# A change to a kernel

A Trainium2 kernel in raw Bass. Each change is traced through the code before it is run; then its result is given, and at the end why.

## The inputs

From the reference program:

~~~python
D_MODEL = 1024
BATCH = 1
SEQ = 256
DEPTH = 1
N_MEM = 256
GDN_HEADS = 4
GDN_DK = 128
GDN_DV = 128
GDN_CONV = 4
GDN_CHUNK = 64
DIFF_HEADS = 4
DIFF_DQK = 64
DIFF_DV = 2 * DIFF_DQK
Q_BLOCK = 128
XA_HEADS = 4
XA_DH = D_MODEL // XA_HEADS
N_EXPERTS = 32
TOP_K = 4
D_FF = D_MODEL
SWIGLU_ALPHA = 1.702
SWIGLU_LIMIT = 7.0
MOE_BLOCK = 128
LN_EPS = 1e-5
RMS_EPS = 1e-6
DEEPNORM_ALPHA = (2 * DEPTH) ** 0.25
DEEPNORM_BETA = (8 * DEPTH) ** -0.25
GDN_QK_W = GDN_HEADS * GDN_DK
GDN_V_W = GDN_HEADS * GDN_DV
DIFF_QK_W = DIFF_HEADS * 2 * DIFF_DQK
DIFF_V_W = DIFF_HEADS * DIFF_DV
MIX_WIDTH = GDN_V_W + DIFF_V_W
IN_SIZES = (GDN_QK_W, GDN_QK_W, GDN_V_W, GDN_V_W, GDN_HEADS, GDN_HEADS, DIFF_QK_W, DIFF_QK_W, DIFF_V_W)
IN_COLS = sum(IN_SIZES)
kernel_name = 'hybrid_gdn_diffattn_memxattn_moe_deepnorm'
~~~

The reference program's inputs, by name, type and shape:

~~~text
x: float32 [1, 256, 1024]
mem: float32 [1, 256, 1024]
w_in: float32 [1, 1024, 3592]
gdn_conv_w: float32 [1, 4, 1, 1536]
gdn_a_log: float32 [1, 4]
gdn_dt_bias: float32 [1, 4]
gdn_norm_w: float32 [1, 128]
diff_lq1: float32 [1, 64]
diff_lk1: float32 [1, 64]
diff_lq2: float32 [1, 64]
diff_lk2: float32 [1, 64]
diff_norm_w: float32 [1, 128]
w_out: float32 [1, 1024, 1024]
ln1_g: float32 [1, 1024]
ln1_b: float32 [1, 1024]
xa_wq: float32 [1, 1024, 1024]
xa_wk: float32 [1, 1024, 1024]
xa_wv: float32 [1, 1024, 1024]
xa_wo: float32 [1, 1024, 1024]
ln2_g: float32 [1, 1024]
ln2_b: float32 [1, 1024]
router_w: float32 [1, 1024, 32]
router_b: float32 [1, 32]
exp_w_gate: float32 [1, 32, 1024, 1024]
exp_b_gate: float32 [1, 32, 1024]
exp_w_up: float32 [1, 32, 1024, 1024]
exp_b_up: float32 [1, 32, 1024]
exp_w_down: float32 [1, 32, 1024, 1024]
exp_b_down: float32 [1, 32, 1024]
ln3_g: float32 [1, 1024]
ln3_b: float32 [1, 1024]
~~~

## The kernel

This version passes the check below. Parts that the changes do not touch are left out, as marked.

~~~python
from contextlib import ExitStack
import numpy as np
import concourse.bass as bass
from concourse import mybir
F32 = mybir.dt.float32
I32 = mybir.dt.int32
ALU = mybir.AluOpType
ACT = mybir.ActivationFunctionType
AX_X = mybir.AxisListType.X
P = 128
D_MODEL = 1024
SEQ = 256
TB = SEQ // P
KC = D_MODEL // P
HALF = D_MODEL // 2
# ... lines 16 to 19 left out
HEADS = 4
GDN_DK = 128
# ... lines 22 to 24 left out
PAIRS = TB * HEADS
# ... lines 26 to 30 left out
N_EXPERTS = 32
# ... lines 32 to 39 left out
K_ID, K_IOTA, K_UT, K_US, K_ONE, K_CM, K_SOLVE = 0, 128, 192, 320, 448, 576, 960
# ... lines 41 to 49 left out
    last = light.pop()
# ... lines 51 to 56 left out
    return np.array(order + [last])
def constants():
# ... lines 59 to 65 stand in the diff
    future = np.where(c > r, NEG, 0.0)
    out[:, K_CM:K_CM + P] = future
# ... lines 68 to 79 left out
    out[:, K_SOLVE + S_BLOCK:K_SOLVE + S_BLOCK + 4] = r // 32 == np.arange(4)[None, :]
    return out
# ... lines 82 to 89 stand in the diff
    u += [("M32", "A"), ("X32", "D"), ("km0", "A"), ("M64", "A"), ("sc0_0", "D"), ("sc0_1", "D"), ("X64", "D")]
    u += [("km1", "A"), ("sc1_0", "D"), ("sc1_1", "D"), ("aT0", "A")]
    u += [("U0", "A"), ("U1", "A"), ("WT", "A"), ("sc2_0", "D"), ("sc2_1", "D"), ("S", "A"), ("O0", "A"), ("aT1", "A")]
    u += [("WS", "D"), ("sc3_0", "D"), ("sc3_1", "D"), ("km2", "A"), ("aT2", "A"), ("O1", "A")]
    u += [("km3", "A"), ("aT3", "A"), ("vm0", "A"), ("OD0", "A"), ("OD1", "A"), ("vm1", "A")]
# ... lines 95 to 110 stand in the diff
    return UNIT_AT[name] % 8
def before_in_bank(name):
    return LAST_USE[name] if name in LAST_USE else UNITS[UNIT_AT[name] - 8][0]
def emptied(name):
    at = UNIT_AT[name]
    engine = UNITS[at][1]
    return engine, sum(e == engine for _, e in UNITS[:at + 1])
# ... lines 118 to 133 left out
def trunk_kernel(nc, d, out):
    ctx = ExitStack()
    with ctx:
        def sb(name, cols, dt=F32, rows=P):
            return ctx.enter_context(nc.sbuf_tensor(name, [rows, cols], dt))
        def sem(name):
            return ctx.enter_context(nc.semaphore(name))
# ... lines 141 to 166 left out
        xT = xT_mem[:, :].rearrange("p (k t) -> p k t", k=KC)
        mem3 = mem_mem[:, :].rearrange("p (b n) -> p b n", b=TB)
        memT = memT_mem[:, :].rearrange("p (k t) -> p k t", k=KC)
        cin = conv_in[:, :].rearrange("p (c t) -> p c t", c=CONV_CHUNKS)
        cout = conv_out[:, :].rearrange("p (c t) -> p c t", c=CONV_CHUNKS)
        qn, kn, vT = cout[:, 0:4, :], cout[:, 4:8, :], cout[:, 8:12, :]
        def pairs(mem, at, n=PAIRS):
            return mem[:, at:at + n * P].rearrange("p (g s) -> p g s", g=n)
        Dm, DT, L = pairs(conv_in, 0), pairs(conv_in, 1024), pairs(conv_in, 2048)
        X, XT, u_sb = Dm, DT, L
# ... lines 177 to 183 stand in the diff
        dqk3 = dqk[:, :].rearrange("p (k t) -> p k t", k=KC)
        dv3 = dv[:, :].rearrange("p (b n) -> p b n", b=TB)
        km3 = km[:, :].rearrange("p (k t) -> p k t", k=KC)
        vm3 = vm[:, :].rearrange("p (b n) -> p b n", b=TB)
        dp = [vm[:, 768 * i:768 * (i + 1)].rearrange("p (c n) -> p c n", c=2) for i in range(2)]
        aT = xT_mem[:, 0:4 * 384].rearrange("p (h n) -> p h n", h=4)
        o_flat = m1_mem
# ... lines 191 to 194 left out
        ident = kst[:, K_ID:K_ID + P]
        upper = kst[:, K_UT:K_UT + P]
        strict = kst[:, K_US:K_US + P]
        ones = kst[:, K_ONE:K_ONE + P]
# ... lines 199 to 206 left out
        products = conv_out[:, 1024:1280]
# ... lines 208 to 220 left out
        g_log = take(8)
        gcum = take(8)
        eg = take(8)
        begs = take(8)
        tails = take(8)
# ... lines 226 to 244 left out
        eps_rms = take(1)
# ... lines 246 to 248 left out
        M, G, pos = (take(64) for _ in range(3))
        assert at[0] <= 704
        LOW_HIGH = [(slice(64 * i, 64 * i + 32), slice(64 * i + 32, 64 * i + 64)) for i in range(2)]
        def row_b(v, n, k):
            return v.unsqueeze(2).broadcast_to([P, n, k])
# ... lines 254 to 274 left out
        xgT = conv_in[:, 2304:2560].rearrange("p (v h u s) -> p v h u s", v=2, h=2, u=2)
        gselT = conv_in[:, 2560:2816]
        gpad = conv_in[:, 2816:3072].rearrange("p (b c e) -> p b c e", b=TB, c=2)
        gsel = conv_in[:, 2816:3072].rearrange("p (b c s) -> p b c s", b=TB, c=4)
        gsel_rows = conv_in[:, 2816:3072].rearrange("p (b s) -> p b s", b=TB)
        y_sb = tail_mem[:, 0:512]
        ebias = tail_mem[:, 512:1024].rearrange("p (w n) -> p w n", w=2)
# ... lines 282 to 288 stand in the diff
        banks = [ctx.enter_context(nc.psum_tensor(f"bank{i}", [P, 512], F32)) for i in range(8)]
        def bank(name):
            return banks[bank_at(name)]
        acc = [[bank(f"acc{2 * b + h}") for h in range(2)] for b in range(TB)]
        gu_bank, xgT_bank = bank("xg0"), bank("xgT0")
        guT_bank = y_bank = bank("etab")
        xg_bank = gselT_bank = bank("cum")
        unit_filled = sem("unit_filled")
        act_emptied = sem("act_emptied")
        dve_emptied = sem("dve_emptied")
        ring_full = [sem(f"ring_full{s}") for s in range(SLOTS)]
        odd_full = [sem(f"odd_full{role}") for role in range(6)]
# ... lines 301 to 307 stand in the diff
        ld_ln = sem("ld_ln")
        y_zero = sem("y_zero")
        alpha_ready = sem("alpha_ready")
        ld_rt, ld_bias, ld_bdown = sem("ld_rt"), sem("ld_bias"), sem("ld_bdown")
# ... lines 312 to 315 left out
        conv_ready = sem("conv_ready")
        silu_ready = sem("silu_ready")
# ... lines 318 to 324 stand in the diff
        eps_set = sem("eps_set")
        var_in, var_out = sem("var_in"), sem("var_out")
# ... lines 327 to 335 left out
        ln_ready = sem("ln_ready")
# ... lines 337 to 359 left out
        def wait_emptied(eng, name):
            engine, count = emptied(name)
            eng.wait_ge(act_emptied if engine == "A" else dve_emptied, count)
# ... lines 363 to 373 stand in the diff
                    sp.dma_start(lam_raw[:, 64 * i:64 * i + 64], d[name][0:1, :].partition_broadcast(P)).then_inc(ld_vec, 16)
                for dst, name in ((gnw, "gdn_norm_w"), (dnw, "diff_norm_w")):
                    sp.dma_start(dst, d[name][0:1, :].partition_broadcast(P)).then_inc(ld_vec, 16)
                sp.dma_start(ln_mem[:, 0:N_SOLVE], d["consts"][:, K_SOLVE:K_RANK]).then_inc(ld_lev, 16)
                sp.dma_start(mem3, d["mem"][0].rearrange("(b p) n -> p b n", p=P)).then_inc(ld_mem, 16)
                sp.dma_start(rb, d["router_b"][0:1, :].partition_broadcast(P)).then_inc(ld_rt, 16)
            for i, (name, col, cols, half) in enumerate(ATTENTION_LOADS):
# ... lines 381 to 406 left out
            sp.wait_ge(unit_filled, UNIT_AT["xs3"] + 1)
# ... lines 408 to 410 left out
            sp.wait_ge(unit_filled, UNIT_AT["oT3"] + 1)
# ... lines 412 to 451 left out
            for h in range(2):
                cols = slice(h * HALF, (h + 1) * HALF)
                sp.wait_ge(out_ready, h + 1)
                sp.dma_start(out[0, 0:P, cols], x3[:, 0, cols]).then_inc(out_stored, 16)
# ... lines 456 to 461 stand in the diff
            pool.memset(minus_half, -0.5)
# ... lines 463 to 467 left out
            pool.affine_select(out=Dm, in_=Dm, pattern=[[0, PAIRS], [-1, P]], compare_op=ALU.is_gt, fill=0.0,
                               base=0, channel_multiplier=1).then_inc(dec_ready, 1)
            pool.wait_ge(dec_exp, 2)
            pool.affine_select(out=DT, in_=DT, pattern=[[0, PAIRS], [1, P]], compare_op=ALU.is_ge, fill=0.0,
                               base=0, channel_multiplier=-1).then_inc(dec_ready, 1)
            pool.wait_ge(lmat_ready, 2)
            pool.wait_ge(unit_filled, UNIT_AT["ktok1"] + 1)
# ... lines 475 to 489 left out
            pool.wait_ge(unit_filled, UNIT_AT["x1T3"] + 1)
# ... lines 491 to 498 left out
            root(8, rstd_fin[0])
# ... lines 500 to 511 stand in the diff
            act.dma_start(dt_b, d["gdn_dt_bias"][0:1, :].partition_broadcast(P)).then_inc(ld_gate, 16)
# ... lines 513 to 515 left out
            def filled(name):
                act.wait_ge(unit_filled, UNIT_AT[name] + 1)
                return bank(name)
            def empty(name, dst, src=None, func=ACT.Copy, **kw):
                ps = filled(name)
                act.activation(dst, ps[:, :] if src is None else src(ps), func, **kw).then_inc(act_emptied, 1)
            def as3(n):
                return lambda ps: ps[:, :].rearrange("p (g s) -> p g s", g=n)
            act.wait_ge(eps_set, 1)
            act.wait_ge(gate_step, 1)
            act.activation(sp_a, sp_a, ACT.Exp, scale=-1.0).then_inc(exp_ready, 1)
            act.activation(sp_b, sp_b, ACT.Exp, scale=-1.0).then_inc(exp_ready, 1)
            act.activation(a_log, a_log, ACT.Exp).then_inc(exp_ready, 1)
            act.wait_ge(exp_ready, 2)
            act.activation(sp_b, sp_b, ACT.Ln, bias=1.0).then_inc(exp_ready, 1)
# ... lines 531 to 539 left out
            empty("qk3", cin[:, 6:8, PAD:], as3(2))
            silu(2)
            empty("v0", cin[:, 8:10, PAD:], as3(2))
            silu(3)
            empty("v1", cin[:, 10:12, PAD:], as3(2))
            silu(4)
# ... lines 546 to 557 stand in the diff
            act.activation(eg, gcum, ACT.Exp).then_inc(exp_ready, 1)
            act.wait_ge(dec_in, 1)
            act.activation(tails[:, 0:4], tails[:, 0:4], ACT.Exp).then_inc(exp_ready, 1)
            act.wait_ge(qd_in, 1)
            act.activation(qd, qd, ACT.Exp).then_inc(qd_exp, 1)
            act.wait_ge(dec_in, 2)
            act.activation(Dm, Dm, ACT.Exp, scale=-1.0).then_inc(dec_exp, 1)
            act.wait_ge(dec_in, 3)
            act.activation(DT, DT, ACT.Exp).then_inc(dec_exp, 1)
# ... lines 567 to 578 left out
            def empty_T(name, i, dst, gains=None):
                ps = filled(f"{name}{i}")
                tok = slice((i // 2) * P, (i // 2 + 1) * P)
                if gains is None:
                    act.activation(dst[:, 4 * (i % 2):4 * (i % 2) + 4, tok], as3(4)(ps), ACT.Copy).then_inc(act_emptied, 1)
                    return
                for j in range(4):
                    k = 4 * (i % 2) + j
                    last = act.activation(dst[:, k, tok], ps[:, j * P:(j + 1) * P], ACT.Identity,
                                          scale=gains[0][:, k:k + 1], bias=gains[1][:, k:k + 1])
                last.then_inc(act_emptied, 1)
            def diff_exp(h, c):
                i = 2 * h + c
                act.wait_ge(sm_in, i + 1)
                for q, (a, b) in enumerate(((0, P), (P, 3 * P))):
                    act.activation(dp[h % 2][:, c, a:b], dp[h % 2][:, c, a:b], ACT.Exp, scale=DIFF_SCALE,
                                   bias=stat_nb[:, 4 * (h % 2) + 2 * c + q:4 * (h % 2) + 2 * c + q + 1],
# ... lines 596 to 598 left out
            def empty_head_out(name, dst, i, b, col):
# ... lines 600 to 603 left out
                act.activation(dst, ps[:, :], ACT.Copy).then_inc(act_emptied, 1)
# ... lines 605 to 609 left out
            last.then_inc(act_emptied, 1)
# ... lines 611 to 634 left out
            empty_vm(0)
            empty_head_out("OD0", od_sb[:, 0:512], 2, 0, 512)
# ... lines 637 to 645 stand in the diff
                empty_T("x1T", i, xT, (gcol1, bcol1))
            def cross_exp(h):
                act.wait_ge(xsm_in, h + 1)
                for b in range(TB):
                    act.activation(xp[:, h, b, :], bank(f"xs{h}")[:, b * 256:(b + 1) * 256], ACT.Exp, scale=XA_SCALE,
                                   bias=stat_nb[:, 2 * h + b:2 * h + b + 1],
# ... lines 652 to 667 left out
            for h in range(2):
                act.dma_start(y_sb[64 * h:64 * h + N_EXPERTS, :], d["exp_b_down"][0][:, h * HALF:(h + 1) * HALF]).then_inc(ld_bdown, 16)
            act.dma_start(router_w.rearrange("p (k e) -> p k e", k=KC),
# ... lines 671 to 677 stand in the diff
            empty_pT(2)
            empty_oT(0)
            empty_oT(1)
            empty_pT(3)
            empty_oT(2)
# ... lines 683 to 691 stand in the diff
            act.activation(expl, expl, ACT.Exp).then_inc(rt_exp, 1)
            empty("GT", gselT, lambda ps: ps[:, 0:256])
            def block_copies(n):
# ... lines 695 to 699 left out
                act.activation(hT, mg, ACT.Sigmoid, scale=SWIGLU_ALPHA).then_inc(sig_ready, 1)
# ... lines 701 to 706 left out
            def last_copies():
# ... lines 708 to 712 left out
                act.activation(hT, mg, ACT.Sigmoid, scale=SWIGLU_ALPHA).then_inc(sig_ready, 1)
# ... lines 714 to 727 left out
            for h in range(2):
                cols = slice(h * HALF, (h + 1) * HALF)
                act.wait_ge(out_ready, h + 3)
                act.dma_start(out[0, P:SEQ, cols], x3[:, 1, cols]).then_inc(out_stored, 16)
        @block.tensor
        def _(pe):
            def begin(name):
                u = UNIT_AT[name]
                if u >= 8:
                    wait_emptied(pe, before_in_bank(name))
                return bank(name)
            def need(*names):
                for name in names:
                    wait_emptied(pe, name)
# ... lines 742 to 749 left out
            def channel_major(name, w, chunks, src):
                ps = begin(name)
                for j, c in enumerate(chunks):
                    for k in range(KC):
                        last = pe.matmul(ps[:, j * SEQ:(j + 1) * SEQ], w(k)[:, c * P:(c + 1) * P], src[:, k, :],
                                         start=(k == 0), stop=(k == KC - 1))
                last.then_inc(unit_filled, 1)
            def token_major(name, srcT, b, w, col, parts=()):
                ps = begin(name)
                for k in range(KC):
                    if k in dict(parts):
                        need(dict(parts)[k])
# ... lines 762 to 778 stand in the diff
                if k < 3:
                    pe.wait_ge(ld_first[k], 16)
                else:
                    arrived(0)
                for i in range(4):
                    ps = begin(f"qk{i}") if k == 0 else bank(f"qk{i}")
                    pe.matmul(ps[:, 0:SEQ], w(k)[:, 2 * i * P:(2 * i + 1) * P], xT[:, k, :], start=(k == 0), stop=False)
# ... lines 786 to 816 left out
            for i in range(2):
                channel_major(f"v{i}", through(2, 3), (2 * i, 2 * i + 1), xT)
            used_up(2, "qk3")
            token_major("z0", xT, 0, through(2, 3), 512)
            pe.wait_ge(gate_step, 2)
# ... lines 822 to 841 stand in the diff
                w, c = through(7, 8), 2 * i + j
                for k in range(KC):
                    last = pe.matmul(ps[:, j * SEQ:(j + 1) * SEQ], w(k)[:, c * P:(c + 1) * P], memT[:, k, :],
                                     start=(k == 0), stop=(k == KC - 1))
                return last
            def km_unit(i):
                channel_major(f"km{i}", through(7, 8), (2 * i, 2 * i + 1), memT)
            def vm_unit(i):
                token_major(f"vm{i}", memT, i // 2, through(11, 12), (i % 2) * HALF)
            def per_head(name, product):
                ps = begin(name)
# ... lines 853 to 864 stand in the diff
                    per_head(f"{name}{b}", lambda o, h: pe.matmul(o, kn[:, h, tok], other[:, h, tok], start=True, stop=True))
            for b in range(TB):
                per_head(f"ktok{b}", lambda o, h: pe.transpose(o, kn[:, h, b * P:(b + 1) * P], ident))
            dqk_unit(1)
            for g in range(TB):
                pe.wait_ge(lmat_ready, g + 1)
                per_head(f"LT{g}", lambda o, h: pe.transpose(o, L[:, 4 * g + h, :], ident))
# ... lines 872 to 1016 left out
            channel_major("xq3", through(13, 14), (6, 7), xT)
            cross_scores(2)
# ... lines 1019 to 1030 stand in the diff
                for m in range(2):
                    for b in range(TB):
                        last = pe.transpose(ps[:, (2 * m + b) * P:(2 * m + b + 1) * P], xp[:, h, b, m * P:(m + 1) * P], ident)
                last.then_inc(unit_filled, 1)
            def cross_out(h):
                need(f"pT{h}")
# ... lines 1037 to 1056 left out
            pe.matmul(begin("rw")[:, 0:2 * N_EXPERTS], ones, router_sums, start=True, stop=True).then_inc(unit_filled, 1)
# ... lines 1058 to 1069 left out
            wo_steps(begin("wo2"), 2, range(0, 8)).then_inc(unit_filled, 1)
# ... lines 1071 to 1074 left out
            wo_steps(begin("wo1"), 1, range(0, 8)).then_inc(unit_filled, 1)
# ... lines 1076 to 1086 left out
            def begin_sum(i):
                pe.matmul(begin(f"acc{i}")[:, :], alpha_eye, x3[:, i // 2, (i % 2) * HALF:(i % 2 + 1) * HALF],
                          start=True, stop=False).then_inc(unit_filled, 1)
            need("rw", "x2T1")
            route(begin("rt0"), 0, range(0, 8)).then_inc(unit_filled, 1)
# ... lines 1092 to 1105 left out
            ps = begin("pos")
            pe.matmul(ps[:, 0:32], strict, M[:, 0:32], start=True, stop=True)
            pe.matmul(ps[:, 32:64], ones, M[:, 0:32], start=True, stop=False)
            pe.wait_ge(chosen, 2)
            pe.matmul(ps[:, 32:64], strict, M[:, 32:64], start=False, stop=True)
            pe.matmul(ps[0:32, 64:65], M[:, 0:32], ones[:, 0:1], start=True, stop=False)
# ... lines 1112 to 1121 stand in the diff
                        pe.wait_ge(ln_ready, normalised)
                    quarters = x3[:, b, :].rearrange("p (h c u v) -> p h u c v", h=2, u=2, v=2)
# ... lines 1124 to 1134 left out
            gather(begin("xg0"), 5).then_inc(unit_filled, 1)
            need("xg0")
            gathered_T(begin("xgT0")).then_inc(unit_filled, 1)
# ... lines 1138 to 1165 left out
            def work(n, p, odd, first=False, last_block=False):
# ... lines 1167 to 1197 left out
                if last_block:
# ... lines 1199 to 1203 left out
                    stay_busy(xgT_bank, 8)
                arrived(G1)
                arrived(U1)
                for k in range(4, KC):
# ... lines 1208 to 1213 stand in the diff
                    need("cum", "etab", "GT")
                    pe.sem_inc(gselT_done, 1)
# ... lines 1216 to 1267 left out
        def _(dve):
            tt, ts, stt = dve.tensor_tensor, dve.tensor_scalar, dve.scalar_tensor_tensor
            def filled(name):
                dve.wait_ge(unit_filled, UNIT_AT[name] + 1)
# ... lines 1272 to 1278 stand in the diff
            dve.wait_ge(ba_parted, 1)
            dve.tensor_copy(ba_parts, bank("ba")[:, 0:SEQ]).then_inc(ba_copied, 1)
            ps = filled("ba")
            dve.tensor_copy(ba, ps[:, SEQ:SEQ + 16]).then_inc(dve_emptied, 1)
            dve.tensor_copy(columns, filled("columns")[:, 0:80]).then_inc(dve_emptied, 1)
# ... lines 1284 to 1287 left out
            dve.wait_ge(ld_gate, 32)
# ... lines 1289 to 1291 left out
            stt(sp_b, sp_c, -1.0, sp_c, ALU.mult, ALU.max).then_inc(gate_step, 1)
# ... lines 1293 to 1296 left out
            tt(sp_c, sp_c, sp_b, ALU.add)
            dve.drain()
            dve.reciprocal(beta, beta)
            tt(s3[2], s3[2], a_log.unsqueeze(1).broadcast_to([P, 2, 4]), ALU.mult)
# ... lines 1301 to 1307 stand in the diff
            dve.wait_ge(pad_zero, 1)
            for j in range(6):
# ... lines 1310 to 1322 left out
            for i in range(2):
                tt(lam_raw[:, 128 * i:128 * i + 64], lam_raw[:, 128 * i:128 * i + 64], lam_raw[:, 128 * i + 64:128 * i + 128], ALU.mult)
# ... lines 1325 to 1328 left out
            dve.sem_inc(lam_in, 1)
            ts(dnw_keep[:, :], dnw, 1.0 - LAMBDA_INIT, None, ALU.mult)
# ... lines 1331 to 1343 stand in the diff
            ts(DT, diff, 0.0, None, ALU.min).then_inc(dec_in, 1)
            wait_emptied(dve, "z1")
# ... lines 1346 to 1355 stand in the diff
            dve.wait_ge(exp_ready, 6)
            tt(begs, beta, eg, ALU.mult)
            for g in range(TB):
                tt(vbeta[:, 4 * g:4 * g + 4, :], as3(filled(f"vtok{g}"), 4), row_b(beta[:, 4 * g:4 * g + 4], 4, P),
                   ALU.mult).then_inc(dve_emptied, 1)
            dve.wait_ge(dec_ready, 1)
            for g in range(TB):
# ... lines 1363 to 1367 left out
                dve.sem_inc(dve_emptied, 1)
                dve.sem_inc(lmat_ready, 1)
            dve.wait_ge(dec_ready, 2)
            for g in range(TB):
                tt(AT[:, 4 * g:4 * g + 4, :], as3(filled(f"KQ{g}"), 4), DT[:, 4 * g:4 * g + 4, :], ALU.mult).then_inc(dve_emptied, 1)
            ps = as3(filled("ktok0"), 4)
            tt(ktail, ps, row_b(tails[:, 0:4], 4, P), ALU.mult)
            tt(kbg[:, 0:4, :], ps, row_b(begs[:, 0:4], 4, P), ALU.mult).then_inc(dve_emptied, 1)
            tt(kbg[:, 4:8, :], as3(filled("ktok1"), 4), row_b(begs[:, 4:8], 4, P), ALU.mult).then_inc(dve_emptied, 1)
# ... lines 1377 to 1401 left out
            def shifted(h, c):
                if h >= 2:
                    dve.wait_ge(unit_filled, UNIT_AT[f"aT{h - 2}"] + 1)
# ... lines 1405 to 1407 left out
                tt(p, ps[:, 0:384], causal, ALU.add).then_inc(dve_emptied, 1)
# ... lines 1409 to 1431 left out
            dve.sem_inc(dve_emptied, 1)
# ... lines 1433 to 1435 left out
            ts(XT[0:64, :, 64:128], ps[0:64, :].rearrange("p (g s) -> p g s", g=PAIRS), -1.0, None, ALU.mult).then_inc(dve_emptied, 1)
# ... lines 1437 to 1441 left out
            def mean_square(i):
                part = rs16[:, 4 * i:4 * i + 4]
                ts(part, part, 1.0 / P, RMS_EPS, ALU.mult, ALU.add).then_inc(var_in, 1)
# ... lines 1445 to 1458 left out
            tt(vnew, u_sb[:, 4:8, :], ps, ALU.subtract).then_inc(vnew_ready, 1)
            dve.drain()
            dve.sem_inc(dve_emptied, 1)
# ... lines 1462 to 1487 left out
            def residual(name, b, h, stats=bn3):
                part = x3[:, b, h * HALF:(h + 1) * HALF]
                stt(part, part, ALPHA, filled(name)[:, :], ALU.mult, ALU.add).then_inc(dve_emptied, 1)
                dve.drain()
                dve.bn_stats(stats[:, h, :], part)
            def empty_T(name, gains):
# ... lines 1494 to 1498 left out
                last.then_inc(dve_emptied, 1)
            for b in range(TB):
                dve.tensor_copy(xT[:, 4:8, b * P:(b + 1) * P], as3(filled(f"mixT{2 * b + 1}"), 4)).then_inc(dve_emptied, 1)
            for b in range(TB):
# ... lines 1503 to 1505 left out
                if b == 0:
                    dve.wait_ge(unit_filled, UNIT_AT["x1T1"] + 1)
# ... lines 1508 to 1511 left out
                    tt(x3[:, 0, :], x3[:, 0, :], ln_b, ALU.add).then_inc(ln_ready, 1)
            empty_T("x1T3", (gcol1, bcol1))
            def cross_probs(h):
                dve.wait_ge(xsm_exp, 2 * h + 2)
                dve.sem_inc(dve_emptied, 1)
                dve.reciprocal(stat_r[:, 2 * h:2 * h + 2], stat_l[:, 2 * h:2 * h + 2])
                dve.drain()
                tt(xp[:, h, :, :], xp[:, h, :, :], row_b(stat_r[:, 2 * h:2 * h + 2], 2, 256), ALU.mult).then_inc(xp_ready, 1)
# ... lines 1520 to 1528 left out
            ts(alpha_eye, ident, ALPHA, None, ALU.mult).then_inc(alpha_ready, 1)
# ... lines 1530 to 1542 left out
            dve.sem_inc(dve_emptied, 1)
# ... lines 1544 to 1550 left out
            def choose(b):
                top = top8[:, 8 * b:8 * b + 8]
                stt(l3[:, b, :], filled(f"rt{b}")[:, 0:N_EXPERTS], rstd_fin[b], rb, ALU.mult, ALU.add).then_inc(dve_emptied, 1)
# ... lines 1554 to 1560 left out
                ts(M3[:, b, :], M3[:, b, :], NEG, None, ALU.is_equal).then_inc(chosen, 1)
# ... lines 1562 to 1567 left out
            dve.wait_ge(unit_filled, UNIT_AT["x2T1"] + 1)
            stt(x3[:, 0, :], x3[:, 0, :], mv_fin[0][:, 0:1], ln_g, ALU.subtract, ALU.mult)
            dve.drain()
            stt(x3[:, 0, :], x3[:, 0, :], rstd_fin[0], ln_b, ALU.mult, ALU.add).then_inc(ln_ready, 1)
# ... lines 1572 to 1577 left out
            def finish_half(h):
                cols = slice(h * HALF, (h + 1) * HALF)
                stt(x3[:, 1, cols], x3[:, 1, cols], rstd_fin[1], ln_b[:, cols], ALU.mult, ALU.add).then_inc(ln_ready, 1)
            dve.wait_ge(unit_filled, UNIT_AT["x2T3"] + 1)
# ... lines 1582 to 1605 left out
            dve.sem_inc(dve_emptied, 1)
# ... lines 1607 to 1630 left out
            dve.sem_inc(dve_emptied, 1)
# ... lines 1632 to 1634 left out
            ts(erow, ps[0:1, 0:2 * TABLE], float(N_EXPERTS - 1), None, ALU.min).then_inc(dve_emptied, 1)
# ... lines 1636 to 1657 left out
            def block_vectors(n, e, last_block=False):
# ... lines 1659 to 1684 left out
                tt(hT, mu, hT, ALU.mult).then_inc(hT_ready, 1)
# ... lines 1686 to 1696 left out
            def centred(b, h, minus_mean):
                x, g, _ = halves(b, h)
                stt(x, acc[b][h][:, :], minus_mean, g, ALU.add, ALU.mult)
            def scaled(b, h):
                x, _, shift = halves(b, h)
                stt(x, x, rstd_fin[b], shift, ALU.mult, ALU.add).then_inc(out_ready, 1)
# ... lines 1703 to 1734 left out
def kernel(**inputs):
# ... lines 1736 to 1741 left out
    for name in _INS:
        a = _np.ascontiguousarray(inputs[name])
        arrays[f"in_{name}_dram"] = a
        args[name] = nc.dram_tensor(f"in_{name}_dram", a.shape, _mybir.dt.from_np(a.dtype), kind="ExternalInput").ap()
    a = constants()
    arrays["in_consts_dram"] = a
    args["consts"] = nc.dram_tensor("in_consts_dram", a.shape, _mybir.dt.from_np(a.dtype), kind="ExternalInput").ap()
# ... lines 1749 to 1752 left out
~~~

## The check

Each version is built for the chip and then run in the instruction-level simulator with its race detector on. The run must end, and the outputs must be finite and agree with the reference within bounds. A version can fail by a data race, a semaphore race, a deadlock, NaN or inf, wrong values, a read of memory that it has not written, or a refusal by the build. The simulator fills memory that was never written with NaN and refuses most reads of bytes that still belong to an earlier tile. The race detector takes semaphore waits and drains, with what follows from them, as order. Queue order serves between TensorE's matmuls and transposes, except in the row-tile case below; on another engine it does not order a compute instruction's write after an earlier compute instruction's read, whatever the distance. It also counts as data races, when nothing orders them, two engines on one PSUM bank and 32-partition quadrant, reads included; two matmuls from different row tiles of one tiling mode into one bank and quadrant; and two Pool instructions in which different Q7 cores both read or both write the same 16 partitions, the cores being counted from each operand's start partition. A wait on an engine's compute instruction covers its earlier compute instructions. Most reads of SBUF or PSUM bytes last written under another tensor's name are refused, padding included.

## Change 1, to the kernel above

~~~diff
--- before.py
+++ after.py
@@ -59,7 +59,6 @@
     r = np.arange(P)[:, None]
     c = np.arange(P)[None, :]
     out = np.zeros((P, K_END), np.float32)
-    out[:, K_ID:K_ID + P] = r == c
     out[:, K_UT:K_UT + P] = r <= c
     out[:, K_US:K_US + P] = r < c
     out[:, K_ONE:K_ONE + P] = 1.0
@@ -82,8 +81,8 @@
 def unit_table():
     u = [(f"xT{i}", "D") for i in (0, 2, 1, 3)] + [("qk0", "A"), ("ba", "D"), ("columns", "D")]
     u += [(f"qk{i}", "A") for i in range(1, 4)] + [(f"v{i}", "A") for i in range(2)]
-    u += [("z0", "A"), ("gcum", "D"), ("R0", "D"), ("R1", "D"), ("z1", "A")]
-    u += [(f"ss{i}", "A") for i in range(4)]
+    u += [("z0", "A"), ("gcum", "D"), ("R", "D")] + [(f"R{h}", "D") for h in range(4)] + [("z1", "A"), ("ss", "A")]
+    u += [(f"norm{i}", "D") for i in range(4)]
     u += [("dqk0", "A"), ("vtok0", "D"), ("vtok1", "D")]
     u += [("KK0", "D"), ("KK1", "D"), ("KQ0", "D"), ("KQ1", "D"), ("ktok0", "D"), ("ktok1", "D"), ("dqk1", "A")]
     u += [("LT0", "A"), ("LT1", "A"), ("dqk2", "A"), ("dqk3", "A"), ("dv0", "A"), ("dv1", "A")] + [(f"memT{i}", "A") for i in range(4)]
@@ -95,16 +94,16 @@
     u += [("mixT0", "A"), ("mixT1", "D"), ("mixT2", "A"), ("mixT3", "D")]
     u += [("h0", "D"), ("h1", "D"), ("h2", "D"), ("x1T0", "A"), ("x1T1", "A"), ("h3", "D"), ("x1T2", "A"), ("x1T3", "D")]
     u += [("xq0", "A"), ("xq1", "A"), ("xs0", "D"), ("xq2", "A"), ("xs1", "D"), ("xq3", "A"), ("xs2", "D")]
-    u += [("xs3", "D"), ("vm2", "A"), ("bT", "A"), ("pT0", "A"), ("pT1", "A"), ("vm3", "A"), ("pT2", "A"), ("oT0", "A")]
+    u += [("xs3", "D"), ("vm2", "A"), ("pT0", "A"), ("pT1", "A"), ("vm3", "A"), ("pT2", "A"), ("oT0", "A")]
     u += [("oT1", "A"), ("pT3", "A"), ("oT2", "A"), ("oT3", "A"), ("rw", "D")]
     u += [("wo0", "D"), ("wo2", "D"), ("x2T0", "A"), ("wo1", "D"), ("x2T2", "A"), ("x2T1", "A"), ("wo3", "D")]
-    u += [("rt0", "D"), ("x2T3", "A"), ("rt1", "D"), ("acc0", "kept"), ("pos", "D"), ("acc1", "kept"), ("xg0", "A")]
-    u += [("xgT0", "A"), ("cum", "D"), ("etab", "D"), ("acc2", "kept"), ("acc3", "kept"), ("GT", "A")]
+    u += [("rt0", "D"), ("x2T3", "A"), ("rt1", "D"), ("acc0", "kept"), ("pos", "D"), ("bT", "A"), ("xg0", "A")]
+    u += [("xgT0", "A"), ("cum", "D"), ("etab", "D"), ("acc1", "kept"), ("acc2", "kept"), ("acc3", "kept"), ("GT", "A")]
     return u
 UNITS = unit_table()
 UNIT_AT = {name: i for i, (name, _) in enumerate(UNITS)}
 N_UNITS = len(UNITS)
-LAST_USE = {"xgT0": "pos", "cum": "rt1", "etab": "x2T3", "GT": "etab", "acc2": "wo3", "acc3": "rt0"}
+LAST_USE = {"xgT0": "pos", "cum": "rt1", "etab": "x2T3", "GT": "etab", "bT": "x2T1", "acc1": "bT", "acc2": "wo3", "acc3": "rt0"}
 def bank_at(name):
     while name in LAST_USE:
         name = LAST_USE[name]
@@ -177,7 +176,10 @@
         wT, S_sb = pairs(conv_in, 0, 4), pairs(conv_in, 512, 4)
         LT, M1, AT, kbg, vbeta = pairs(lt_mem, 0), pairs(m1_mem, 0), pairs(at_mem, 0), pairs(kv_mem, 0), pairs(kv_mem, 1024)
         ktail, qd = pairs(tail_mem, 0, 4), pairs(tail_mem, 512, 4)
-        gB, diff, vnew = M1, LT, pairs(lt_mem, 0, 4)
+        diff, vnew = LT, pairs(lt_mem, 0, 4)
+        gB = m1_mem[:, 0:256].rearrange("p (g s) -> p g s", g=PAIRS)
+        gcum_rows = m1_mem[:, 256:512]
+        first_row = at_mem[:, 0:P]
         sq_mem = kv_mem
         sq = sq_mem.rearrange("p (c t) -> p c t", c=8)
         sz3 = sz[:, :].rearrange("p (b n) -> p b n", b=TB)
@@ -282,7 +284,8 @@
         hT = kst[:, K_UT:K_UT + 256].rearrange("p (j f s) -> p j f s", j=4, f=2)
         selw = kst[:, K_CM + P:K_CM + P + TB * CAP].rearrange("p (b s) -> p b s", b=TB)
         alpha_eye = kst[:, K_CM:K_CM + P]
-        bias_raw = m1_mem[0:2 * N_EXPERTS, :].rearrange("p (w c j) -> p w j c", w=2, j=4)
+        bias_rows = conv_in[0:2 * N_EXPERTS, 1024:2048]
+        bias_raw = bias_rows.rearrange("p (w c j) -> p w j c", w=2, j=4)
         T_P, T_E, T_CUM, T_ORDER, T_LAST = 0, TABLE, 2 * TABLE, 2 * TABLE + N_EXPERTS, 2 * TABLE + 2 * N_EXPERTS
         def last_block_number(eng):
             return eng.value_load(itab[0:1, T_LAST:T_LAST + 1], min_val=N_EXPERTS - 1, max_val=MAX_BLOCKS - 1)
@@ -301,7 +304,8 @@
         ring_used = sem("ring_used")
         ld_x = [sem(f"ld_x{i}") for i in range(4)]
         ld_first = [sem(f"ld_first{k}") for k in range(3)]
-        ld_ident, ld_gate = sem("ld_ident"), sem("ld_gate")
+        ld_gate = sem("ld_gate")
+        ident_ready, row_ready = sem("ident_ready"), sem("row_ready")
         ld_const, ld_lev, ld_mem, ld_vec, ld_ba = (sem(n) for n in ("ld_const", "ld_lev", "ld_mem", "ld_vec", "ld_ba"))
         ba_zero, ba_picked = sem("ba_zero"), sem("ba_picked")
         ba_parted, ba_copied = sem("ba_parted"), sem("ba_copied")
@@ -318,7 +322,6 @@
         sq_ready = sem("sq_ready")
         exp_ready = sem("exp_ready")
         gate_step = sem("gate_step")
-        qk_normed = sem("qk_normed")
         dec_in, dec_exp, dec_ready = sem("dec_in"), sem("dec_exp"), sem("dec_ready")
         qd_in, qd_exp = sem("qd_in"), sem("qd_exp")
         l2_exp = sem("l2_exp")
@@ -363,11 +366,17 @@
         block = ctx.enter_context(nc.Block())
         @block.sync
         def _(sp):
-            for h in range(2):
+            def load_x(h):
                 sp.dma_start(x3[:, 0, h * HALF:(h + 1) * HALF], d["x"][0, 0:P, h * HALF:(h + 1) * HALF]).then_inc(ld_x[h], 16)
-            for k in range(4):
+            def load_first_rows(k):
                 sp.dma_start(slots[0][:, k, :], d["w_in"][0, k * P:(k + 1) * P, C_QK:C_QK + 1024])\
                     .then_inc(ring_full[0] if k == 3 else ld_first[k], 16)
+            load_x(0)
+            load_first_rows(0)
+            load_first_rows(1)
+            load_x(1)
+            load_first_rows(2)
+            load_first_rows(3)
             def load_needed_later():
                 sp.dma_start(kst[:, K_ID + P:N_CONST], d["consts"][:, K_ID + P:N_CONST]).then_inc(ld_const, 16)
                 for i, name in enumerate(["diff_lq1", "diff_lk1", "diff_lq2", "diff_lk2"]):
@@ -456,6 +465,10 @@
             sp.wait_ge(out_stored, 64)
         @block.gpsimd
         def _(pool):
+            pool.memset(ident, 1.0)
+            pool.drain()
+            pool.affine_select(out=ident, in_=ident, pattern=[[-1, P]], compare_op=ALU.is_equal, fill=0.0, base=0,
+                               channel_multiplier=1).then_inc(ident_ready, 1)
             pool.memset(dqk[:, 0:256], 0.0).then_inc(ba_zero, 1)
             pool.memset(cin[:, :, 0:PAD], 0.0).then_inc(pad_zero, 1)
             pool.memset(eps_rms, RMS_EPS).then_inc(eps_set, 1)
@@ -500,12 +513,13 @@
             root(9, rstd_fin[1])
         @block.scalar
         def _(act):
-            act.dma_start(ident, d["consts"][:, K_ID:K_ID + P]).then_inc(ld_ident, 16)
-            for h in range(2):
+            def load_x(h):
                 act.dma_start(x3[:, 1, h * HALF:(h + 1) * HALF], d["x"][0, P:SEQ, h * HALF:(h + 1) * HALF]).then_inc(ld_x[2 + h], 16)
+            load_x(0)
             act.dma_start(columns_raw[0:48, :], d["gdn_conv_w"][0].rearrange("t o (c p) -> (t o c) p", p=P)).then_inc(ld_cols, 16)
             for i, name in enumerate(("ln1_g", "ln1_b", "ln2_g", "ln2_b")):
                 act.dma_start(columns_raw[48 + 8 * i:56 + 8 * i, :], d[name][0].rearrange("(k p) -> k p", p=P)).then_inc(ld_cols, 16)
+            load_x(1)
             act.wait_ge(ba_zero, 1)
             act.dma_start(w_ba[:, :, 0:8], d["w_in"][0, :, C_BA:C_BA + 8].rearrange("(k p) n -> p k n", p=P)).then_inc(ld_ba, 16)
             act.dma_start(a_log, d["gdn_a_log"][0:1, :].partition_broadcast(P)).then_inc(ld_gate, 16)
@@ -546,12 +560,9 @@
             empty("z0", sz3[:, 0, :], func=ACT.Silu)
             silu(5)
             empty("z1", sz3[:, 1, :], func=ACT.Silu)
-            for i in range(4):
-                empty(f"ss{i}", sq_mem[:, 512 * i:512 * (i + 1)], func=ACT.Ln, bias=eps_rms)
-            act.wait_ge(act_emptied, emptied("ss3")[1])
-            for i in range(4):
-                part = sq_mem[:, 512 * i:512 * (i + 1)]
-                act.activation(part, part, ACT.Exp, scale=-0.5).then_inc(l2_exp, 1)
+            empty("ss", sq_mem[:, 0:512], func=ACT.Ln, bias=eps_rms)
+            act.wait_ge(act_emptied, emptied("ss")[1])
+            act.activation(sq_mem[:, 0:512], sq_mem[:, 0:512], ACT.Exp, scale=-0.5).then_inc(l2_exp, 1)
             act.wait_ge(lam_in, 1)
             act.activation(lamv[:, 0:2], lamv[:, 0:2], ACT.Exp).then_inc(lam_exp, 1)
             act.wait_ge(gate_step, 3)
@@ -637,9 +648,6 @@
             empty_head_out("OD1", od_sb[:, 512:1024], 3, 1, 512)
             empty_vm(1)
             act.wait_ge(mix_ready, 2)
-            for w, n in enumerate(["exp_b_gate", "exp_b_up"]):
-                act.dma_start(m1_mem[0:2 * N_EXPERTS, HALF * w:HALF * (w + 1)],
-                              d[n][0].rearrange("e (f c) -> (e f) c", f=2)).then_inc(ld_bias, 16)
             empty_T("mixT", 0, xT)
             empty_T("mixT", 2, xT)
             for i in range(3):
@@ -671,7 +679,6 @@
                           d["router_w"][0].rearrange("(k p) e -> p k e", p=P)).then_inc(ld_rt, 16)
             act.dma_start(ranks, d["consts"][0:N_EXPERTS, K_RANK:K_END]).then_inc(ld_rank, 16)
             empty_vm(2)
-            empty("bT", ebias, as3(2))
             empty_pT(0)
             empty_pT(1)
             empty_vm(3)
@@ -683,9 +690,13 @@
             empty_oT(3)
             for i in (0, 2, 1):
                 empty(f"x2T{i}", x2T[i // 2][:, 4 * (i % 2):4 * (i % 2) + 4, :], as3(4))
+            act.wait_ge(unit_filled, UNIT_AT["wo3"] + 1)
+            for w, n in enumerate(["exp_b_gate", "exp_b_up"]):
+                act.dma_start(bias_rows[:, HALF * w:HALF * (w + 1)], d[n][0].rearrange("e (f c) -> (e f) c", f=2)).then_inc(ld_bias, 16)
             ps = filled("x2T3")
             act.activation(x2T[1][:, 4:6, :], ps[:, 0:256].rearrange("p (k t) -> p k t", k=2), ACT.Copy).then_inc(x2T3_first, 1)
             act.activation(x2T[1][:, 6:8, :], ps[:, 256:512].rearrange("p (k t) -> p k t", k=2), ACT.Copy).then_inc(act_emptied, 1)
+            empty("bT", ebias, as3(2))
             empty("xg0", xg_sb, lambda ps: ps[:, 0:256])
             empty("xgT0", xgT, lambda ps: ps[:, 0:256].rearrange("p (v h u s) -> p v h u s", v=2, h=2, u=2))
             act.wait_ge(rt_in, 1)
@@ -762,17 +773,28 @@
                     last = pe.matmul(ps[:, :], srcT[:, k, b * P:(b + 1) * P], w(k)[:, col:col + 512],
                                      start=(k == 0), stop=(k == KC - 1))
                 last.then_inc(unit_filled, 1)
+            def token_steps(name, srcT, b, w, col, steps):
+                ps = begin(name) if steps[0] == 0 else bank(name)
+                for k in steps:
+                    last = pe.matmul(ps[:, :], srcT[:, k, b * P:(b + 1) * P], w(k)[:, col:col + 512],
+                                     start=(k == 0), stop=(k == KC - 1))
+                return last
             def through(*loads):
                 return lambda k: slots[loads[k // 4] % SLOTS][:, k % 4, :]
             def used_up(n, after):
                 pe.wait_ge(unit_filled, UNIT_AT[after] + 1)
                 pe.sem_inc(ring_used, n)
-            pe.wait_ge(ld_ident, 16)
+            def stay_busy(ps, products):
+                for _ in range(products):
+                    pe.matmul(ps[:, 0:P], ident, ident, start=True, stop=True)
+            pe.wait_ge(ident_ready, 1)
+            stay_busy(banks[7], 7)
             def x_T(i):
                 pe.wait_ge(ld_x[i], 16)
                 transpose_block(f"xT{i}", x3[:, i // 2, :], range(4 * (i % 2), 4 * (i % 2) + 4))
             x_T(0)
             x_T(2)
+            stay_busy(banks[7], 3)
             w = through(0, 1)
             need("xT2")
             for k in range(KC // 2):
@@ -822,20 +844,34 @@
             pe.wait_ge(ld_const, 16)
             ps = begin("gcum")
             pe.matmul(ps[:, 0:PAIRS], upper, g_log, start=True, stop=True).then_inc(unit_filled, 1)
+            ps = begin("R")
             for g in range(TB):
-                ps = begin(f"R{g}")
                 for h in range(HEADS):
-                    last = pe.matmul(ps[:, h * P:(h + 1) * P], gB[:, 4 * g + h, :], upper, start=True, stop=True)
-                last.then_inc(unit_filled, 1)
-            token_major("z1", xT, 1, through(2, 3), 512)
+                    last = pe.matmul(ps[32 * h:32 * h + 32, g * P:(g + 1) * P], gB[:, 4 * g + h, :], upper, start=True, stop=True)
+            last.then_inc(unit_filled, 1)
+            token_steps("z1", xT, 1, through(2, 3), 512, range(0, 4))
+            need("R")
+            pe.wait_ge(row_ready, 1)
+            for h in range(HEADS):
+                ps = begin(f"R{h}")
+                row = slice(32 * h, 32 * h + 32)
+                pe.matmul(ps[:, 0:256], first_row[row, :], gcum_rows[row, :], start=True, stop=True).then_inc(unit_filled, 1)
+            token_steps("z1", xT, 1, through(2, 3), 512, range(4, 8)).then_inc(unit_filled, 1)
+            ps = begin("ss")
             for i in range(4):
                 pe.wait_ge(sq_ready, i + 1)
-                ps = begin(f"ss{i}")
-                pe.matmul(ps[:, :], ones, sq_mem[:, 512 * i:512 * (i + 1)], start=True, stop=True).then_inc(unit_filled, 1)
+                last = pe.matmul(ps[32 * i:32 * i + 32, :], ones[:, 0:32], sq_mem[:, 512 * i:512 * (i + 1)], start=True, stop=True)
+            last.then_inc(unit_filled, 1)
             arrived(4)
             arrived(5)
             def dqk_unit(i):
                 channel_major(f"dqk{i}", through(4, 5), (2 * i, 2 * i + 1), xT)
+            def dqk_part(ps, i, j):
+                w, c = through(4, 5), 2 * i + j
+                for k in range(KC):
+                    last = pe.matmul(ps[:, j * SEQ:(j + 1) * SEQ], w(k)[:, c * P:(c + 1) * P], xT[:, k, :],
+                                     start=(k == 0), stop=(k == KC - 1))
+                return last
             def dv_unit(b):
                 token_major(f"dv{b}", xT, b, lambda k: dv_w[:, k, :], 0)
             def km_part(ps, i, j):
@@ -853,12 +889,19 @@
                 for h in range(HEADS):
                     last = product(ps[:, h * P:(h + 1) * P], h)
                 last.then_inc(unit_filled, 1)
-            dqk_unit(0)
+            bank_dqk0 = begin("dqk0")
+            dqk_part(bank_dqk0, 0, 0)
+            pe.wait_ge(l2_exp, 1)
+            for i in range(4):
+                ps = begin(f"norm{i}")
+                row = slice(32 * i, 32 * i + 32)
+                pe.matmul(ps[:, :], first_row[row, :], sq_mem[row, 0:512], start=True, stop=True).then_inc(unit_filled, 1)
+            dqk_part(bank_dqk0, 0, 1).then_inc(unit_filled, 1)
             used_up(2, "z1")
             pe.wait_ge(silu_ready, 6)
             for b in range(TB):
                 per_head(f"vtok{b}", lambda o, h: pe.transpose(o, vT[:, h, b * P:(b + 1) * P], ident))
-            pe.wait_ge(qk_normed, 4)
+            need("norm3")
             for name, other in (("KK", kn), ("KQ", qn)):
                 for b in range(TB):
                     tok = slice(b * P, (b + 1) * P)
@@ -1019,12 +1062,6 @@
             used_up(2, "xq3")
             cross_scores(3)
             vm_unit(2)
-            pe.wait_ge(ld_bias, 32)
-            ps = begin("bT")
-            for w in range(2):
-                for j in range(4):
-                    last = pe.transpose(ps[:, (4 * w + j) * 64:(4 * w + j + 1) * 64], bias_raw[:, w, j, :], ident[0:64, 0:64])
-            last.then_inc(unit_filled, 1)
             def probs_T(h):
                 pe.wait_ge(xp_ready, h + 1)
                 ps = begin(f"pT{h}")
@@ -1112,10 +1149,12 @@
             pe.matmul(ps[0:32, 64:65], M[:, 32:64], ones[:, 0:1], start=False, stop=True)
             pe.matmul(ps[0:32, 96:128], ones[:, 0:32], M[:, 0:32], start=True, stop=False)
             pe.matmul(ps[0:32, 96:128], ones[:, 0:32], M[:, 32:64], start=False, stop=True).then_inc(unit_filled, 1)
-            begin_sum(1)
-            def stay_busy(ps, products):
-                for _ in range(products):
-                    pe.matmul(ps[:, 0:P], ident, ident, start=True, stop=True)
+            pe.wait_ge(ld_bias, 32)
+            ps = begin("bT")
+            for w in range(2):
+                for j in range(4):
+                    last = pe.transpose(ps[:, (4 * w + j) * 64:(4 * w + j + 1) * 64], bias_raw[:, w, j, :], ident[0:64, 0:64])
+            last.then_inc(unit_filled, 1)
             def gather(ps, normalised=None):
                 for b in range(TB):
                     if b == 1 and normalised:
@@ -1208,6 +1247,7 @@
                     last = gate_up(k)
                 last.then_inc(gu_done, 1)
                 if first:
+                    begin_sum(1)
                     begin_sum(2)
                     begin_sum(3)
                     gates_T()
@@ -1272,7 +1312,12 @@
                 return bank(name)
             def as3(ps, n):
                 return ps[:, :].rearrange("p (g s) -> p g s", g=n)
-            dve.wait_ge(ld_ident, 16)
+            dve.memset(first_row, 0.0)
+            dve.drain()
+            for c in range(4):
+                last = dve.memset(first_row[32 * c:32 * c + 1, :], 1.0)
+            last.then_inc(row_ready, 1)
+            dve.wait_ge(ident_ready, 1)
             dve.reduce_sum(ba_pick, ident.rearrange("p (c n) -> p n c", c=4)[:, 0:8, :], AX_X).then_inc(ba_picked, 1)
             for i in (0, 2, 1, 3):
                 dve.tensor_copy(xT[:, 4 * (i % 2):4 * (i % 2) + 4, (i // 2) * P:(i // 2 + 1) * P], as3(filled(f"xT{i}"), 4)).then_inc(dve_emptied, 1)
@@ -1301,7 +1346,7 @@
             dve.drain()
             ts(g_log, sp_c, -1.0, None, ALU.mult)
             dve.drain()
-            dve.tensor_copy(gB, row_b(g_log, PAIRS, P))
+            dve.tensor_copy(gB, row_b(g_log, PAIRS, 32))
             dve.drain()
             dve.sem_inc(gate_step, 1)
             names = {0: "qk0", 1: "qk1", 2: "qk2", 3: "qk3", 4: "v0", 5: "v1"}
@@ -1331,13 +1376,15 @@
             dve.tensor_copy(gcum, filled("gcum")[:, 0:PAIRS]).then_inc(dve_emptied, 1)
             dve.drain()
             dve.sem_inc(gate_step, 1)
-            for g in range(TB):
-                ps = as3(filled(f"R{g}"), 4)
-                if g == 0:
-                    tt(tails[:, 0:4], ps[:, :, P - 1:P].rearrange("p g s -> p (g s)"), gcum[:, 0:4], ALU.subtract)
-                else:
-                    dve.tensor_copy(qd, ps).then_inc(qd_in, 1)
-                tt(diff[:, 4 * g:4 * g + 4, :], ps, row_b(gcum[:, 4 * g:4 * g + 4], 4, P), ALU.subtract).then_inc(dve_emptied, 1)
+            dve.tensor_copy(gcum_rows, filled("R")[:, 0:256]).then_inc(dve_emptied, 1)
+            for h in range(HEADS):
+                ps = filled(f"R{h}")[:, 0:256].rearrange("p (g s) -> p g s", g=TB)
+                tt(tails[:, h:h + 1], ps[:, 0, P - 1:P], gcum[:, h:h + 1], ALU.subtract)
+                last = dve.tensor_copy(qd[:, h, :], ps[:, 1, :])
+                if h == HEADS - 1:
+                    last.then_inc(qd_in, 1)
+                by_head = diff.rearrange("p (g h) s -> p h g s", g=TB)[:, h, :, :]
+                tt(by_head, ps, row_b(gcum.rearrange("p (g h) -> p h g", g=TB)[:, h, :], TB, P), ALU.subtract).then_inc(dve_emptied, 1)
             dve.drain()
             dve.sem_inc(dec_in, 1)
             ts(Dm, diff, 0.0, None, ALU.max).then_inc(dec_in, 1)
@@ -1346,10 +1393,9 @@
             tt(sz[:, :].rearrange("p (g s) -> p g s", g=PAIRS), sz[:, :].rearrange("p (g s) -> p g s", g=PAIRS),
                tile_b(gnw, PAIRS, P), ALU.mult)
             for i in range(4):
-                dve.wait_ge(l2_exp, i + 1)
                 part = conv_out[:, 512 * i:512 * (i + 1)]
-                stt(part, part, GDN_DK ** -0.5 if i < 2 else 1.0, sq_mem[:, 512 * i:512 * (i + 1)],
-                    ALU.mult, ALU.mult).then_inc(qk_normed, 1)
+                stt(part, part, GDN_DK ** -0.5 if i < 2 else 1.0, filled(f"norm{i}")[:, :],
+                    ALU.mult, ALU.mult).then_inc(dve_emptied, 1)
             dve.wait_ge(qd_exp, 1)
             dve.drain()
             tt(qd, qd, qn[:, :, P:SEQ], ALU.mult)
~~~

### Trace

1. Hunks in order.
 - `constants()`: the identity column block is no longer filled.
 - `unit_table()`: `R` plus four `R{h}`, one `ss`, four `norm{i}`; `bT` moves behind `pos`; `acc1` moves behind `etab`. `LAST_USE` gains `"bT": "x2T1"` and `"acc1": "bT"`.
 - Views: `gB` becomes m1_mem 0:256, `gcum_rows` m1_mem 256:512, `first_row` at_mem 0:128; `bias_rows` becomes conv_in[0:64, 1024:2048].
 - Semaphores: `ld_ident` and `qk_normed` go; `ident_ready` and `row_ready` arrive.
 - SP and Activation: the input DMAs are reordered.
 - Pool: builds `ident`.
 - Activation: one Ln and one Exp for `ss`; the bias DMAs and the `bT` copy move later.
 - PE: `stay_busy` early, `token_steps`, `R`, `R{h}`, `ss`, `norm{i}`, a split `dqk0`, `bT` after `pos`, `begin_sum(1)` inside `work`.
 - DVE: `first_row`, a 32-wide `gB`, per-head `R`, `norm` read from PSUM.

2. Is `ident` written before every read? Pool does `pool.memset(ident, 1.0)`, drains, then selects with value p - j equal to 0, which leaves the diagonal. `ident_ready` reaches 1. PE and DVE both wait for 1 before use, and the `ld_const` DMA starts at `K_ID + P`, so it misses these bytes. The removed `ld_ident` has no printed waiter left. Closed.

3. Unit indices at the front: xT 0-3, qk0 4, ba 5, columns 6, qk1-3 7-9, v0 10, v1 11, z0 12, gcum 13, R 14, R0-R3 15-18, z1 19, ss 20, norm0-3 21-24, dqk0 25, vtok0 26. Banks: R 6; R0-R3 7, 0, 1, 2; z1 3; ss 4; norms 5, 6, 7, 0; dqk0 1. `unit_filled` rises in that order on PE: z1's first half adds nothing, the four R{h} add 15-18, and z1's second half then adds its own. dqk0 likewise adds after norm3. The early `stay_busy` writes bank 7, whose first unit, qk1, is issued later by PE. Nothing reads bank 7 earlier in the printed lines.

4. Are the R values right? R[32h+r, 128g+t] is the cumulative gate for index 4g+h, and every row of a quadrant is equal. All four quadrants and 256 columns are written before DVE copies `[:, 0:256]`. `first_row` holds 1.0 in rows 0, 32, 64 and 96 and zero elsewhere, so K=32 from partition 32h broadcasts row 32h to 128 partitions. Starts at 0/32/64/96 match what the Trainium skill's TensorE page gives for row and column tiles. Different row tiles go to different banks: 7, 0, 1, 2 and later 5, 6, 7, 0. Where a bank recurs (R0 and norm2 in 7; R1 and norm3 in 0), `begin` waits for the earlier unit's DVE read. The open z1 group in bank 3 and the finished first half of dqk0 in bank 1 are untouched by these.

5. Does PE see `gcum_rows` and `first_row`? `need("R")` waits on the increment of the DVE copy; `row_ready` follows a drain and the last memset. AT later overwrites at_mem only after `filled("KQ0")`, behind norm3 on PE. Uses of at_mem before that in left-out lines cannot be seen.

6. DVE per head, h=0: tails[:, 0:1] from ps[:, 0, 127:128] minus gcum column 0; qd[:, 0, :] from the g=1 half; diff at pairs 0 and 4. At h=3: columns 3, pairs 3 and 7. Shapes are [128,1], [128,128] and [128,2,128]. `qd_in` rises once, on the last copy, and a drain precedes `dec_in`. Each instruction has at most one PSUM input. Closed.

7. Sum of squares: quadrant i of bank 4 gets chunk i. Activation writes Ln into sq_mem 0:512 after `filled("ss")`, so PE has read all four chunks; Exp follows a wait on `act_emptied`. PE waits `l2_exp` 1, then norm{i} broadcasts row 32i. DVE multiplies from PSUM and adds to `dve_emptied` four times, before vtok, in unit order. `need("norm3")` replaces `qk_normed` 4 with the same cover. Could this deadlock? R0-R3 and z1 wait on qk1-3, v0 and v1 being emptied by Activation, all ahead of its z1 step; ss waits on z0. DVE waits on R only after gcum. No cycle shows.

8. Tail of the table, with wo0 at index a: wo0 a, wo2 a+1, x2T0 a+2, wo1 a+3, x2T2 a+4, x2T1 a+5, wo3 a+6, rt0 a+7, x2T3 a+8, rt1 a+9, acc0 a+10, pos a+11, bT a+12, xg0 a+13. By `% 8`, acc0 has x2T0's bank, pos wo1's, and xg0, which has no LAST_USE entry, has x2T1's bank, a+5.
 `bT` goes through `"bT": "x2T1"` to bank a+5 as well, and `"acc1": "bT"` follows to a+5. Bank a+4, x2T2's, which acc1 held before the change (index a+12), is left with no user. So bT, xg0 and acc1 share one bank.

9. Do the waits allow for that sharing? `begin("xg0")` uses `UNITS[UNIT_AT[name] - 8]`, index a+5, so it waits for x2T1 to be emptied, not bT. PE issues the bT transposes, then `gather(begin("xg0"), 5)`, into the same bank. Activation does `empty("bT", ebias, as3(2))`, reading all 512 columns, after `filled("bT")`. No printed wait puts the gather behind that read; `ln_ready` 5 comes from DVE. The gather's own operand waits are in left-out lines, but a PE wait on Activation's bT count is not printed. The PSUM page says a TensorE write and a ScalarE read on one bank and quadrant collide, and the check counts that as a data race.

10. Could a hidden wait in the gather save it? Even then acc1 remains. `gu_bank` is `bank("xg0")`, bank a+5. In `work`, after `last.then_inc(gu_done, 1)`, PE runs `begin_sum(1)` at once when `first`. `begin("acc1")` waits only for bT to be emptied, which Activation did long before. Its matmul writes all 512 columns of the bank whose gate/up product has just been announced through `gu_done`. Whoever empties that product reads after `gu_done`, and nothing stands between `last.then_inc(gu_done, 1)` and `begin_sum(1)`. This is a second unordered write against a read.
 Values suffer too: with `start=True` the alpha·x sum overwrites the gate/up result, and later gate/up groups clear and overwrite the kept acc1 sum.

11. The remaining places. The bias DMAs into conv_in wait for wo3's fill, and PE waits `ld_bias` 32 before transposing, so those bytes are written first; some other conv_in 1024:2048 users are in left-out lines. PE reaches bT after rt1, which needs x2T3, and Activation issues the DMAs before the x2T3 copy, so no cycle. acc2 and acc3 sit on a+6 and a+7, GT on etab's bank; these agree with their waits.

12. Weighing: the front half holds together. The bank assignment does not: one bank serves bT, xg0/gate-up and acc1. First met is the xg0 gather against Activation's read of bT; the acc1 write against the gate/up read follows whatever the left-out gather lines hold. Wrong values would follow as well, but the unordered PSUM accesses come first. The forecast is a data race on that PSUM bank.

Verdict before the run: it fails with a data race (chance of passing: 4 in 100).

### Result

The version failed with a data race.

~~~text
PsumBankConflict: PSUM bank conflict (core 0): Activation READ(bank0) and the earlier PE WRITE(bank0) both use PSUM bank 0, partitions 0-31, and nothing orders them: the earlier instruction is PE instruction #848 and engine Activation is only synchronized with PE instructions through #843.
Prior Instruction I-1796 :  PE Matmult wait:S[ln_ready]>=5 out=[dt.float32@bank0_set:[[512, 32], [1, 256]]] in=[dt.float32@main_set+50176:[[55332, 128], [4, 128], [1, 2]], dt.float32@kst_set+736:[[960, 128], [1, 32]]] start_tensor_calc=False stop_tensor_calc=True tile_size=(128, 32) tile_position=(0, 0) 
Current Instruction I-630 : ACT Activation wait:S[unit_filled]>=120 out=[dt.float32@main_set+51712:[[55332, 128], [1, 512]]] in=[dt.float32@bank0_set:[[512, 128], [1, 512]], 0, 1, 0] func=ActivationFunctionType.Copy  update:S[act_emptied]++1
~~~

## Trying a fix

Steps 8 and 9 found this fault. `unit_filled` >= 120 marks `bT`, index 119; bank 0 is that of `x2T1`, index 112. PE #848, waiting for `ln_ready` >= 5, is the `xg0` gather. `bT` and `acc1` need the unused bank of `x2T2`, index 111.

~~~diff
--- before.py
+++ after.py
@@ -104,5 +104,5 @@
 UNIT_AT = {name: i for i, (name, _) in enumerate(UNITS)}
 N_UNITS = len(UNITS)
-LAST_USE = {"xgT0": "pos", "cum": "rt1", "etab": "x2T3", "GT": "etab", "bT": "x2T1", "acc1": "bT", "acc2": "wo3", "acc3": "rt0"}
+LAST_USE = {"xgT0": "pos", "cum": "rt1", "etab": "x2T3", "GT": "etab", "bT": "x2T2", "acc1": "bT", "acc2": "wo3", "acc3": "rt0"}
 def bank_at(name):
     while name in LAST_USE:
~~~

`bT` now waits for Activation to empty `x2T2` and takes bank 7; `acc1` follows there after `bT` is emptied. Bank 0 is left to `xg0` and the gate/up product, and the four kept sums sit in banks 4, 7, 1 and 2, apart from every other late unit. No count changes. The remaining risk is a second fault in left-out lines, such as another use of the `conv_in` bytes under `bias_rows`; that seems unlikely. Chance of passing: 87 in 100.

The patched version passed the check.

The pass confirms that giving `bT` the bank of `x2T2` removes the conflict: the gather and Activation's read of `bT` now use different banks, so they need no order between them. The forecast's "banks 4, 7, 1 and 2" is wrong: `acc0`, index 117, sits in bank 5; bank 4 is that of `cum`. The forecast's "apart from every other late unit" also needs an exception: `acc1` shares bank 7 with `bT`, and its `begin` waits until `bT` is emptied. The other three sums share no bank with another late unit. The patch cures the fault and gives up no part of the change; no other place needs mending. The patched version was not run on a chip.

## Why change 1 failed

The PSUM page gives the deciding rule: two engines on one bank and quadrant need an order, here between Activation's read of `bT` and the `xg0` gather. Before the change neither `bT` nor `acc1` had an entry in `LAST_USE`, so `% 8` gave them banks whose earlier user their own `begin` waited for. A chip could be harmed: the page reports `PSUM_COLLISION` and wrong read data, and the gather can overwrite biases not yet copied.

The trace in hindsight. The trace's forecast was right, and steps 8 and 9 decided it. Step 9 left open a wait in the gather's unseen lines; the message shows one on `ln_ready` and no order from Activation's read.

The second fault, step 10's `begin_sum(1)` into `gu_bank`, was not reached by the failing run, and the readers of that product are in left-out lines. The patched version does not have it, since `"acc1": "bT"` now leads to the bank of `x2T2`. Its pass also settles the doubts of steps 5 and 11, as far as the simulator goes.

To carry over. When a bank override such as `LAST_USE` is added for a moved unit, list every later unit that falls in the same bank, by `% 8` or through another entry, and check that its first write is ordered after the last use of the moved unit's bank; a wait for the unit eight places back does not by itself give that order.
